# A change to a kernel

A Trainium2 kernel in raw Bass. Each change is traced through the code before it is run; then its result is given, and at the end why.

## The inputs

From the reference program:

~~~python
D_MODEL = 1024
BATCH = 1
SEQ = 256
DEPTH = 2
FOX_HEADS = 8
FOX_HEAD_DIM = 64
MLA_HEADS = 8
MLA_Q_RANK = 256
MLA_KV_RANK = 128
MLA_NOPE_DIM = 64
MLA_ROPE_DIM = 32
MLA_V_DIM = 64
ROPE_THETA = 10000.0
DN_HEADS = 8
DN_HEAD_DIM = 64
DN_CONV_WIDTH = 4
DN_CHUNK = 64
D_FF = 2816
Q_BLOCK = 128
N_BRANCH = 3
NORM_EPS = 1e-6
FOX_WIDTH = FOX_HEADS * FOX_HEAD_DIM
MLA_QK_DIM = MLA_NOPE_DIM + MLA_ROPE_DIM
MLA_WIDTH = MLA_HEADS * MLA_V_DIM
DN_WIDTH = DN_HEADS * DN_HEAD_DIM
IN_WIDTHS = (FOX_WIDTH, FOX_WIDTH, FOX_WIDTH, FOX_HEADS,
             MLA_Q_RANK, MLA_KV_RANK, MLA_ROPE_DIM,
             DN_WIDTH, DN_WIDTH, DN_WIDTH, DN_WIDTH, DN_HEADS, DN_HEADS,
             N_BRANCH * D_MODEL)
N_IN = sum(IN_WIDTHS)
CTX_LEN = 256
GRID_W = 64
HEAD_DIM = 64
AXIS_DIM = HEAD_DIM // 2
ATTN_WIDTH = D_MODEL // 2
N_Q_HEADS = ATTN_WIDTH // HEAD_DIM
N_KV_HEADS = N_Q_HEADS // 4
KV_WIDTH = N_KV_HEADS * HEAD_DIM
FOURIER_WIDTH = D_MODEL // 4
FOURIER_GROUP = 64
def setup_inputs(seed=0):
    out = dict(first_inputs(seed))
    for name, value in second_inputs(seed + 1).items():
        if name != "x":
            out[name + "_2"] = value
    return out
def setup_inputs(seed=0):
    import zlib
    import numpy as np
    out = dict(_drawn_inputs(seed))
    spreads = {}
    factors = {'mla_q_norm': 3.885,
     'ctx_2': 3.888,
     'norm1_g_2': 8.0,
     'norm2_g_2': 4.58,
     'q_norm_g_2': 8.0,
     'k_norm_g_2': 8.0,
     'gmlp_v_g_2': 8.0,
     'b_spatial_2': 8.0}
    for name, (base, spread) in spreads.items():
        noise = np.random.default_rng([zlib.crc32(name.encode()), seed]).standard_normal(out[name].shape)
        drawn = base * np.exp(spread * noise) if base else spread * noise
        out[name] = jnp.asarray(drawn.astype(out[name].dtype))
    for name, factor in factors.items():
        out[name] = (out[name] * factor).astype(out[name].dtype)
    return out
~~~

## The kernel

This version passes the check below. Parts that the changes do not touch are left out, as marked.

~~~python
from contextlib import ExitStack
import numpy as np
import concourse.bass as bass
from concourse import mybir
F32 = mybir.dt.float32
BF16 = mybir.dt.bfloat16
I32 = mybir.dt.int32
ALU = mybir.AluOpType
ACT = mybir.ActivationFunctionType
AX_X = mybir.AxisListType.X
EXP_LN = "natural_log_exp_and_others"
P = 128
# ... lines 13 to 25 left out
CHUNK = 64
# ... lines 27 to 62 left out
def places(groups):
    seen, unit, out = {}, 0, {}
    for n, (name, width, units) in enumerate(groups):
# ... lines 66 to 84 left out
    out, seen, at = {}, {}, 0
# ... lines 86 to 100 left out
def one_order():
    def lin(name, *parts):
# ... lines 103 to 160 left out
    at, out, uses = 0, {}, [0, 0, 0]
    last = 2
    for step in order:
# ... lines 164 to 172 left out
SPOT, SPOTS, SPOT_USES = {}, {}, {}
# ... lines 174 to 176 left out
    SPOT[_s], SPOTS[_s], SPOT_USES[_s] = spots(_order)
# ... lines 178 to 191 left out
class Signal:
    def __init__(self, handle, counts, first=0):
        counts.setdefault("twoa", counts.get("two", 0))
        self.handle, self.counts, self.start, at = handle, counts, {}, first
        for sec, (turns, _) in SECTIONS.items():
            self.start[sec] = at
            at += turns * counts.get(sec, 0)
    def at(self, c, k):
        return self.handle, self.counts.get(c.sec, 0) * c.turn + (self.start[c.sec] + k)
class Place:
    def __init__(self, sec, turn=0):
        self.sec, self.turn = sec, turn
def build(nc, stream, x_in, ctx_in, cond, positions, vec1, vec2, bada, consts, tables, out):
    with ExitStack() as ctx:
        def sb(name, shape, dt=F32):
            return ctx.enter_context(nc.sbuf_tensor(name, shape, dt))
        def sem(name):
            return ctx.enter_context(nc.semaphore(name))
        def signal(name, first=0, **counts):
            return Signal(sem(name), counts, first)
        slot = [sb(f"weights{s}", [P, FULL]) for s in range(SLOTS)]
        xT = sb("residual", [P, KD, T])
        act = sb("normed", [P, KD, T])
        hT = sb("hidden", [P, KF2, T])
        sq = sb("squares", [P, KD, T])
# ... lines 217 to 255 left out
        x_m, inv_t, b_m = mats(sq[:, :, :]), mats(qk_f[:, :, :]), mats(qk_m[:, :, :])
# ... lines 257 to 265 left out
        cond_s, ada_s = k_ctx[:, 0, 0:1, :].rearrange("p a (k j) -> p (a k) j", k=KD), qkv[:, 8:12, :].rearrange(
# ... lines 267 to 278 left out
        prob2, probT2 = probs[:, 0:2048].rearrange("p (b e c) -> p b e c", b=2, e=2), probs[:, 2048:3072].rearrange(
# ... lines 280 to 285 left out
        x_diff = [sq[:, 2 * i:2 * i + 2, :].rearrange("p a (b c) -> p (a b) c", c=P) for i in range(3)]
# ... lines 287 to 292 left out
        lin = ctx.enter_context(nc.psum_tensor("units", [P, 2, 512], F32))
# ... lines 294 to 301 left out
        spot_ready = signal("spot_summed", 1, **SPOTS)
# ... lines 303 to 309 left out
        c1_kept, u2_kept, u4_kept = (signal(f"{n}_kept", **MUS) for n in ("c1", "u2", "u4"))
        c11_made, c21_made = (signal(f"{n}_made", 1, **MUS) for n in ("c11", "c21"))
        c22_made = signal("c22_made", **MUS)
        x_taken = signal("chain_bank_taken", 2, **MUS)
        x_diffs = signal("input_differences_made", one=8, ctx=4, two=4)
        hidden_made = signal("hidden_made", one=2 * FFN_UP, ctx=TWO_UP, two=TWO_UP)
# ... lines 316 to 322 stand in the diff
        final_made = sem("final_norm_made")
        final_squares, final_sums, final_rstd = sem("final_squares_made"), sem("final_squares_summed"), sem("final_rstd_made")
        keys_loaded = sem("second_key_weights_loaded")
        kv_scaled, kv_normed = sem("second_key_input_scaled"), sem("second_key_input_normed")
        normed = signal("tile_normed", one=3 * KD, ctx=2 * KD, two=2 * KD)
        mix_normed = signal("mixer_tile_normed", one=KD)
# ... lines 329 to 359 left out
        cond_here = sem("condition_loaded")
        bias_here = sem("adaln_bias_loaded")
        cond_made = sem("condition_gate_made")
# ... lines 363 to 371 left out
        def unit(c, name, i, part=0):
            if name in UQKV:
                u = GROUP[c.sec]["uqkv", 0][1] + UQKV[name] + part
            else:
                u = GROUP[c.sec][name, i][1] + part
            return u, u % 2
        def taken(c, u):
            return lin_taken[u % 2].at(c, u // 2 + 1)
        def spot_of(c, step, i=0):
            n, s, _ = SPOT[c.sec][step][i]
            return n, spot[:, 2 * s:2 * s + 2, :], s
        def spot_use(c, step, i=0):
            _, s, use = SPOT[c.sec][step][i]
            return spot_taken[s].at(c, use + 1)
        def residual(c):
            return (ctx_res, ctx_rstd) if c.sec == "ctx" else (xT, rstd)
        def main(c):
            return c.sec in ("twoa", "two")
        def key_unit(c, part):
            return unit(c, "out", 1, 2)[0] if part else unit(c, "fg", 0, 2)[0]
# ... lines 392 to 398 stand in the diff
            return (Place("one", c.turn - 1), 2) if c.turn else (Place("load"), 0)
        def ada_units(c, which):
            return ADA_AT if which else ADA_FIRST
        def last_layer(c):
            return c.sec == "one" and c.turn == DEPTH - 1
# ... lines 404 to 422 left out
        def mu_bank(c, which, k):
            return lin[:, (k + 1 + which) % 2 if c.sec == "one" else k % 2, 0:T]
# ... lines 425 to 428 left out
        def _(sp):
# ... lines 430 to 432 left out
            for signal_ in (*lin_taken, *spot_taken, spot_ready, c11_made, c21_made):
                sp.sem_inc(signal_.handle, 1)
            base = 0
            for sec, (turns, groups) in SECTIONS.items():
# ... lines 437 to 441 left out
                last = [u + g[2] for (_, u), g in zip(GROUP[sec].values(), groups)]
# ... lines 443 to 455 left out
                def load_small():
                    sp.dma_start(angle[:, 2, :].bitcast(I32), positions.to_broadcast([P, T])).then_inc(pos_here, 16)
                    sp.dma_start(cst[:, :], consts).then_inc(consts_here, 16)
                    sp.dma_start(cond_s, cond).then_inc(cond_here, 16)
                    sp.dma_start(bias_a, bada).then_inc(bias_here, 16)
                def load(n, start, wait):
# ... lines 462 to 493 left out
                if turns == 1:
                    for n in range(len(groups)):
                        load(n, base, before(Place(sec), n))
                        if (sec, n) == ("twoa", 1):
                            load_keys()
                else:
                    for l in range(turns):
                        for n in range(len(groups)):
                            load(n, l * size + base, before(Place(sec, l), n))
# ... lines 503 to 514 left out
        def _(pool):
            def keep(c, l):
                pool.wait_ge(*spot_use(c, ("kdup", 0)))
                pool.tensor_copy(k_ctx[:, l], keys[:, :, T:]).then_inc(kept.handle, 1)
                pool.wait_ge(*taken(c, unit(c, "kuv", 0, 1)[0]))
# ... lines 520 to 540 left out
            pool.wait_ge(*spot_use(c, ("values", 7)))
            pool.wait_ge(*spot_use(c, ("kvdup", 0)))
            pool.wait_ge(*taken(c, key_unit(c, 1)))
            give(slice(1, 2))
        @block.tensor
        def _(pe):
# ... lines 547 to 550 left out
            def free_unit(c, u, before=0):
                pe.wait_ge(*lin_taken[u % 2].at(c, before + u // 2))
                return lin[:, u % 2, :]
            def free_spot(c, step, i=0):
                _, banks, s = spot_of(c, step, i)
                _, _, use = SPOT[c.sec][step][i]
# ... lines 557 to 569 left out
            def square_sums(c, i):
                banks = free_spot(c, ("sum", i))
                if (c.sec, i) == ("ctx", 2):
                    pe.wait_ge(final_sums, 1)
                    pe.matmul(banks[:, 0, 0:T], ones[:, :], act[:, 0, :], start=True, stop=False)
                    pe.matmul(banks[:, 0, 0:T], ones[:, :], act[:, 1, :], start=False, stop=True
                              ).then_inc(spot_ready.handle, 1)
# ... lines 577 to 587 left out
                if c.sec == "one" or i != 1:
                    mm = pe.matmul(banks[:, 0, 0:T], ones[:, :], ctx_part if context else part[:, :], start=True, stop=not late,
                                   skip_group_check=True)
                for n, kt in enumerate(late):
                    if c.sec == "load":
                        pe.wait_ge(*res_squares.at(c, 2))
# ... lines 594 to 600 stand in the diff
                        pe.wait_ge(*res_squares.at(c, square_base(c, i) + 4))
                    mm = pe.matmul(banks[:, 0, 0:T], ones[:, :], sq[:, kt, :], start=False, stop=(n == len(late) - 1),
                                   skip_group_check=True)
                mm.then_inc(spot_ready.handle, 1)
            def ada_sums(c, i):
                banks = free_spot(c, ("ada", i))
                pe.wait_ge(cond_made, 1)
                pe.wait_ge(*ada_loaded.at(c, 16 * (i + 1)))
                for kt in range(KD):
                    for q in range(4):
                        w = vqv[:, kt * 512:kt * 512 + 512].rearrange("p (m c) -> p m c", m=4)[:, :, 32 * q:32 * q + 32]
                        mm = pe.matmul(banks[32 * q:32 * q + 32, 0, 0:P], cond_s[:, kt, :], w, start=(kt == 0),
                                       stop=(kt == KD - 1))
                mm.then_inc(spot_ready.handle, 1)
            def multiply(c, which):
# ... lines 616 to 629 left out
                def normed_tile(k, kt, tile):
                    if k == 0:
                        whole = kt >= 4 and c.sec == "one" and c.turn and not which
                        pe.wait_ge(*normed.at(c, norms + (KD if whole else kt + 1)))
                    return tile
                def raw(k):
                    n_group = MU_GROUP[c.sec][which] + k
                    opening = (c.sec, c.turn, n_group) == ("one", 0, 0)
# ... lines 638 to 699 left out
            def plain(c, name, i, part):
                u, _ = unit(c, name, i, part)
# ... lines 702 to 730 left out
            def dense_part(c, name, i, part, first, end):
                u, bank = unit(c, name, i, part)
# ... lines 733 to 742 left out
            def latnorm(c):
# ... lines 744 to 747 left out
                pe.matmul(banks[:, 0, T:2 * T], ones[:, :], sq[:, 2, :], start=True, stop=True
                          ).then_inc(spot_ready.handle, 1)
            def rows(c):
# ... lines 751 to 761 left out
                mm.then_inc(spot_ready.handle, 1)
            def head_row(head):
                return cst[ROWA:ROWA + ROWS, ROWA + head:ROWA + head + 1]
            def scores(c, i):
                fox, p = i < PAIRS, i % PAIRS
                banks = free_spot(c, ("scores", i))
                if i == 0:
                    u = unit(c, "fk", 0)[0]
                    pe.wait_ge(*taken(c, u))
                    pe.wait_ge(*taken(c, u + 1))
                if i == PAIRS:
                    u = unit(c, "uk", 0)[0]
                    pe.wait_ge(*taken(c, u))
                    pe.wait_ge(*taken(c, u + 1))
# ... lines 776 to 796 left out
                mm.then_inc(spot_ready.handle, 1)
            def turn(c, i):
# ... lines 799 to 804 left out
                mm.then_inc(spot_ready.handle, 1)
            def values(c, i):
                p, vn = i % PAIRS, vn_f if i < PAIRS else vn_m
                if i % PAIRS == 0:
                    u = unit(c, "fv" if i == 0 else "uv", 0)[0]
                    pe.wait_ge(*taken(c, u))
                    pe.wait_ge(*taken(c, u + 1))
                pe.wait_ge(*spot_use(c, ("turn", i)))
# ... lines 813 to 819 left out
                mm.then_inc(spot_ready.handle, 1)
            def krot(c):
                banks = free_spot(c, ("krot", 0))
                pe.matmul(banks[:, 0, 0:T], rot, lat[:, 3, :], start=True, stop=True).then_inc(spot_ready.handle, 1)
            def qrot(c):
                u = unit(c, "uq", 0)[0]
                pe.wait_ge(*taken(c, u + 2))
                pe.wait_ge(*taken(c, u + 3))
# ... lines 828 to 830 left out
                mm.then_inc(spot_ready.handle, 1)
            def l2(c):
                pe.wait_ge(*squares.at(c, 2))
                for j in range(2):
# ... lines 835 to 838 left out
                    mm.then_inc(spot_ready.handle, 1)
            def spread(c, j):
# ... lines 841 to 846 left out
                mm.then_inc(spot_ready.handle, 1)
            def natural(c, j):
# ... lines 849 to 856 left out
                mm.then_inc(spot_ready.handle, 1)
# ... lines 858 to 871 left out
            def decay(c, t):
# ... lines 873 to 877 left out
                mm.then_inc(spot_ready.handle, 1)
            def pairwise(c, name, rhs, t):
# ... lines 880 to 888 left out
                mm.then_inc(spot_ready.handle, 1)
            def sixteen(banks, t, lhs, rhs, turned=False):
# ... lines 891 to 895 left out
                mm.then_inc(spot_ready.handle, 1)
# ... lines 897 to 919 left out
            def wu(c):
# ... lines 921 to 927 left out
                mm.then_inc(spot_ready.handle, 1)
# ... lines 929 to 933 left out
                mm.then_inc(spot_ready.handle, 1)
            def scan_v(c, k):
# ... lines 936 to 943 left out
                mm.then_inc(spot_ready.handle, 1)
            def scan_s(c, k):
# ... lines 946 to 961 left out
                mm.then_inc(spot_ready.handle, 1)
            def onorm(c):
# ... lines 964 to 967 left out
                mm.then_inc(spot_ready.handle, 1)
# ... lines 969 to 1051 left out
            def scores_two(c, i):
# ... lines 1053 to 1063 left out
                mm.then_inc(spot_ready.handle, 1)
            def turn_two(c, i):
                banks = free_spot(c, ("turn", i))
# ... lines 1067 to 1071 left out
                mm.then_inc(spot_ready.handle, 1)
            def values_two(c, i):
                taken_spot(c, ("turn", i), 0)
                banks = free_spot(c, ("values", i))
                n, first = (4, 0) if main(c) else (2, 2)
                for b in range(n):
                    for e in range(2):
                        mm = pe.matmul(banks[HD * e:HD * e + HD, 0, 0:P], vals[:, first + b, i // 4 * HD:i // 4 * HD + HD],
                                       probT2[:, e, b * P:b * P + P], start=(b == 0), stop=(b == n - 1),
                                       skip_group_check=True)
                mm.then_inc(spot_ready.handle, 1)
            def rest_two(c, step):
                rotated = main(c)
                if step == "qnorm":
                    pe.wait_ge(*squares.at(c, 1))
                    banks = free_spot(c, (step, 0))
                    for b in range(2):
                        mm = pe.matmul(banks[:, b, :], blk, sq[:, 2 * b:2 * b + 2, :], start=True, stop=True)
                elif step == "knorm":
                    pe.wait_ge(*squares.at(c, 1))
                    banks = free_spot(c, (step, 0))
                    mm = pe.matmul(banks[:, 0, 0:T], blk, sq[:, 4, :], start=True, stop=True)
# ... lines 1094 to 1103 left out
                elif step == "rot":
# ... lines 1105 to 1108 left out
                    mm.then_inc(spot_ready.handle, 1)
# ... lines 1110 to 1117 left out
                elif step == "fourier":
                    for t in range(2):
                        pe.wait_ge(*taken(c, unit(c, "fg", 0, t)[0]))
# ... lines 1121 to 1140 left out
                mm.then_inc(spot_ready.handle, 1)
            def out_tile(dst, w, i, m, kt, first, last):
                return pe.matmul(dst[:, m * T:m * T + T], w[:, kt * 512 + (2 * (i % 2) + m) * P:kt * 512 + (2 * (i % 2) + m + 1) * P],
                                 o_att[:, kt, :], start=first, stop=last, skip_group_check=True)
            def early(c, n):
                w = group(c, "out", 0)
                for i, kt in EARLY[n]:
                    if kt == 4:
                        dst = free_unit(c, unit(c, "out", 0, i)[0])
                        taken_spot(c, ("mix", 0), 0)
                    else:
                        dst = lin[:, unit(c, "out", 0, i)[1], :]
                        if kt == 6:
# ... lines 1154 to 1165 stand in the diff
                        mm = out_tile(lin[:, bank, :], w, i, m, 3, False, True)
                else:
# ... lines 1168 to 1173 stand in the diff
                    if step == "sum":
                        square_sums(c, i)
                    elif step == "lin":
                        plain_two(c, *i)
                    elif step in ("scores", "turn", "values", "out", "early"):
                        {"scores": scores_two, "turn": turn_two, "values": values_two, "out": out_two,
# ... lines 1180 to 1201 left out
        def _(act_e):
            e_ = act_e
            def activate(dst, src, func, **kw):
                return nc.scalar.activation(dst, src, func, **kw)
            def wait_spot(c, step, i=0):
                n, banks, s = spot_of(c, step, i)
                e_.wait_ge(*spot_ready.at(c, n + 1))
                return banks, spot_taken[s].handle
            def wait_unit(c, u, before=0):
                e_.wait_ge(*lin_ready.at(c, before + u + 1))
                return lin[:, u % 2, :], lin_taken[u % 2].handle
# ... lines 1213 to 1216 left out
            def square_piece(c, k):
                e_.drain()
                e_.wait_ge(*taken(c, pieces(c)[k]))
                activate(sq[:, 2 * k:2 * k + 2, :], residual(c)[0][:, 2 * k:2 * k + 2, :], ACT.Square
                         ).then_inc(res_squares.handle, 1)
            def res_root(c, i, here=False):
# ... lines 1223 to 1225 left out
                root(ctx_rstd if last_layer(c) and i == 2 else residual(c)[1][:, :], banks[:, 0, 0:T], 1.0 / D, free).then_inc(res_rstd.handle, 1)
# ... lines 1227 to 1231 left out
            def load_ada(c, i):
                if i == ADAS:
                    e_.wait_ge(*merged_made.at(c, 4))
                elif i:
                    e_.wait_ge(*spot_ready.at(c, SPOT["one"]["ada", i - 1][0][0] + 1))
                elif c.turn:
                    last_ada = SPOT["one"]["ada", 2 * ADAS - 1][0][0]
                    e_.wait_ge(*spot_ready.at(Place("one", c.turn - 1), last_ada + 1))
                places_, size = STREAM["one"]
                e_.dma_start(vqv[:, :], stream[bass.ds(c.turn * size + places_["ada", i], P * FULL)].rearrange(
                    "(p w) -> p w", p=P)).then_inc(ada_loaded.handle, 16)
            def multiply(c, which):
# ... lines 1244 to 1251 left out
                    second_keys(c, "klin", 1)
                    shifts(c, 1, range(4, KD))
                elif c.sec != "one":
                    shifts(c, 1)
                if not (c.sec == "one" and which):
# ... lines 1257 to 1265 stand in the diff
                    if (c.sec, k) == ("ctx", NEXT_NORM + 1):
                        shifts(Place("twoa"), 0, range(4))
# ... lines 1268 to 1273 stand in the diff
                        keep_c1(k + 1)
                    if c.sec == "one" and k in ada_units(c, which) and (which or k != ada_units(c, which)[-1]):
                        i = ADAS * which + ada_units(c, which).index(k) + 1
                        if i < 2 * ADAS:
                            load_ada(c, i)
                        elif not last_layer(c):
                            load_ada(Place("one", c.turn + 1), 0)
                    if (c.sec, c.turn, which, k) == ("one", 0, 0, 0):
                        load_ada(c, 0)
                    if (c.sec, c.turn, which, k) == ("one", 0, 0, ROTARY_AT + 2):
                        rotary()
                    if (c.sec, k) == ("ctx", FINAL_AT + 1):
                        e_.wait_ge(final_made, KD)
                        for half in (slice(0, 4), slice(4, KD)):
                            activate(act[:, half, :], xT[:, half, :], ACT.Square).then_inc(final_squares, 1)
# ... lines 1289 to 1294 left out
                    if last_layer(c) and which and k == CONTEXT_AT:
                        e_.wait_ge(ctx_here, 16)
                        for half in (slice(0, 4), slice(4, KD)):
                            activate(act[:, half, :], ctx_res[:, half, :], ACT.Square).then_inc(ctx_squares, 1)
                    if k < up:
                        if c.sec == "one":
                            e_.wait_ge(*gate_scaled.at(c, 2 * (up * which + k) + 2))
                            activate(sg[:, 1, :], sg[:, 1, :], ACT.Silu).then_inc(gate_made.handle, 1)
                        else:
# ... lines 1304 to 1306 left out
                            activate(hT[:, 4 * k:4 * k + 2, P:T], two_halves(sg[:, 1, :]), ACT.Square
                                     ).then_inc(gate_made.handle, 1)
                    if k == up + downs and c.sec != "two":
                        e_.wait_ge(*x_taken.at(c, base + up + downs))
                        activate(sq[:, 0:4, :], residual(c)[0][:, 0:4, :], ACT.Square).then_inc(res_squares.handle, 1)
# ... lines 1312 to 1316 left out
                activate(sq[:, 6:8, :], residual(c)[0][:, 6:8, :], ACT.Square).then_inc(res_squares.handle, 1)
                e_.wait_ge(*x_taken.at(c, base + count))
                activate(sq[:, 4:6, :], residual(c)[0][:, 4:6, :], ACT.Square).then_inc(res_squares.handle, 1)
# ... lines 1320 to 1327 left out
            def plain(c, name, part):
                u = unit(c, name, 0, part)[0]
# ... lines 1330 to 1353 left out
            def lat_squares(c):
                u = unit(c, "lat", 0)[0]
                e_.wait_ge(*taken(c, u))
                e_.wait_ge(*taken(c, u + 1))
                activate(sq[:, 0:3, :], lat[:, 0:3, :], ACT.Square).then_inc(squares.handle, 1)
# ... lines 1359 to 1376 left out
            def scores(c, i):
                banks, free = wait_spot(c, ("scores", i))
                e_.wait_ge(*max_made.at(c, i + 1))
                if i >= 2:
                    e_.wait_ge(*spot_ready.at(c, SPOT[c.sec]["turn", i - 2][0][0] + 1))
                for e in range(2):
                    for t, cols_ in enumerate((slice(0, P), slice(P, P + T))):
                        ins = activate(prob[:, i % 2, e, cols_], banks[:, e, cols_], ACT.Exp,
                                       bias=mx[:, i % 2, t, e:e + 1], accum_out=rs[:, i % 2, t, e:e + 1])
                ins.then_inc(free, 1)
            def turn(c, i):
                if i >= 2:
                    e_.wait_ge(*spot_ready.at(c, SPOT[c.sec]["values", i - 2][0][0] + 1))
                banks, free = wait_spot(c, ("turn", i))
                activate(probT[:, i % 2, :, :], banks[:, :, 0:384], ACT.Copy).then_inc(free, 1)
            def silu_qk(c):
                e_.wait_ge(*conv_done.at(c, 1))
                activate(qkv[:, 0:8, :], qkv[:, 0:8, :], ACT.Silu)
            def qk_squares(c):
                activate(sq[:, :, :], qkv[:, 0:8, :], ACT.Square).then_inc(squares.handle, 1)
            def silu_v(c):
                e_.wait_ge(*conv_done.at(c, 2))
                activate(qkv[:, 8:12, :], qkv[:, 8:12, :], ACT.Silu)
                e_.preload_act_table_set(EXP_LN)
            def l2(c):
                for j in range(2):
                    banks, free = wait_spot(c, ("l2", 0), j)
                    dst = sq[:, 4 * j:4 * j + 4, :].rearrange("p (b a) t -> p b (a t)", b=2)
# ... lines 1405 to 1415 left out
            def onorm(c):
                e_.wait_ge(*spot_use(c, ("scan_s", CHUNKS - 1)))
                activate(sq[:, 0:4, :], o_dn, ACT.Square).then_inc(squares.handle, 1)
                e_.preload_act_table_set(EXP_LN)
                banks, free = wait_spot(c, ("onorm", 0))
                root(sq[:, 4:8, :].rearrange("p (b a) t -> p b (a t)", b=2), banks, 1.0 / HD, free
                     ).then_inc(rstds.handle, 1)
            def gate(c, i):
                u = unit(c, "gate", i // 2, i % 2)[0]
                src, free = wait_unit(c, u)
                if i >= 2:
                    e_.wait_ge(*taken(c, unit(c, "br", (i - 2) // 2, i % 2)[0]))
                else:
                    e_.wait_ge(*spot_ready.at(c, SPOT[c.sec]["values", PAIRS - 1][0][0] + 1))
                for m in range(2):
                    col = V_BGATE + 2 * i + m
                    ins = activate(gt[:, i % 2, m, :], src[:, m * T:m * T + T], ACT.Sigmoid, bias=vec[:, col:col + 1])
                ins.then_inc(free, 1)
            def mixer(c):
                for step, i in MIXER:
# ... lines 1436 to 1443 left out
                    elif step == "lin":
# ... lines 1445 to 1450 left out
                    elif step == "level":
                        for t in range(TT):
                            copy_mats(c, ("level", i), t, x_m, t)
                        if i == 5:
                            activate(zs, zs, ACT.Silu).then_inc(z_made.handle, 1)
                    elif step == "evac":
                        plain(c, *i)
                    elif step in ("scores", "turn", "decay", "gate"):
                        {"scores": scores, "turn": turn, "decay": decay, "gate": gate}[step](c, i)
# ... lines 1460 to 1467 left out
            def second_keys(c, step, i):
# ... lines 1469 to 1478 left out
                elif step == "ksquare":
                    activate(k_sq, k_raw, ACT.Square).then_inc(squares.handle, 1)
# ... lines 1481 to 1487 left out
            def lin_two(c, name, part):
                if name == "q":
                    return
                u = unit(c, name, 0, part)[0]
# ... lines 1492 to 1503 left out
            def scores_two(c, i):
# ... lines 1505 to 1507 left out
                if i >= 2:
                    e_.wait_ge(*spot_ready.at(c, SPOT[c.sec]["turn", i - 2][0][0] + 1))
                for e in range(2):
                    ins = activate(prob2[:, i % 2, e, 0:n], banks[:, e, 0:n], ACT.Exp,
                                   bias=mx[:, i % 2, 0, e:e + 1], accum_out=rs[:, i % 2, 0, e:e + 1])
                ins.then_inc(free, 1)
            def rest_two(c, step):
                if step == "squares":
                    for part in range(2):
                        e_.wait_ge(*taken(c, unit(c, "q", 0, part)[0]))
                    activate(sq[:, 0:5, :], qk_m[:, 0:5, :], ACT.Square).then_inc(squares.handle, 1)
                elif step == "qnorm":
                    e_.preload_act_table_set(EXP_LN)
                    banks, free = wait_spot(c, (step, 0))
                    root(sq[:, 0:4, :].rearrange("p (b a) t -> p b (a t)", b=2), banks, 1.0 / HD, free
                         ).then_inc(rstds.handle, 1)
                elif step == "knorm":
                    banks, free = wait_spot(c, (step, 0))
                    root(sq[:, 4, :], banks[:, 0, 0:T], 1.0 / HD, free).then_inc(rstds.handle, 1)
# ... lines 1527 to 1539 left out
            def two(c, order):
                for step, i in order:
# ... lines 1542 to 1544 left out
                        if c.sec == "ctx":
                            res_root(Place("cload"), 0, True)
                    elif step == "csum":
                        res_root(Place("ctx"), 1)
                    elif (step, i) == ("klin", 1):
                        continue
# ... lines 1551 to 1563 stand in the diff
                        banks, free = wait_spot(c, ("turn", i))
                        n = 2 * T if main(c) else T
                        activate(probT2[:, :, 0:n], banks[:, :, 0:n], ACT.Copy).then_inc(free, 1)
                    else:
                        rest_two(c, step)
                multiply(c, 0)
            e_.wait_ge(x_here, 16)
            for half in (slice(0, 4), slice(4, KD)):
                activate(sq[:, half, :], xT[:, half, :], ACT.Square).then_inc(res_squares.handle, 1)
# ... lines 1573 to 1582 left out
        def _(ve):
            def wait_spot(c, step, i=0):
                n, banks, s = spot_of(c, step, i)
                ve.wait_ge(*spot_ready.at(c, n + 1))
                return banks, spot_taken[s].handle
            def wait_unit(c, u, before=0):
                ve.wait_ge(*lin_ready.at(c, before + u + 1))
                return lin[:, u % 2, :], lin_taken[u % 2].handle
# ... lines 1591 to 1600 left out
            def add_squares(c, i, k):
                for kt in range(max(2 * k, 1), 2 * k + 2):
                    ve.drain()
                    if kt == max(2 * k, 1):
                        ve.wait_ge(*res_squares.at(c, square_base(c, i) + k + 1))
                    ins = ve.tensor_tensor(part[:, :], sq[:, 0, :] if kt == 1 else part[:, :], sq[:, kt, :], ALU.add)
                if k == (2 if c.sec == "one" else 1):
                    ins.then_inc(res_sums.handle, 1)
            def add_four(c, i):
                ve.wait_ge(*res_squares.at(c, (0 if c.sec == "load" else square_base(c, i)) + 1))
                ve.tensor_tensor(sq[:, 0:2, :], sq[:, 0:2, :], sq[:, 2:4, :], ALU.add)
                ve.drain()
                ve.tensor_tensor(part[:, :], sq[:, 0, :], sq[:, 1, :], ALU.add).then_inc(res_sums.handle, 1)
            def ada_bias(c, i):
                banks, free = wait_spot(c, ("ada", i))
                ve.wait_ge(bias_here, 16)
                m = bass.ds(c.turn * (4 * ADA_TURN) + 4 * i, 4)
# ... lines 1618 to 1659 left out
            def multiply(c, which):
# ... lines 1661 to 1664 left out
                next_layer = Place("one", c.turn + 1) if first and which and not last_layer(c) else None
                res = residual(c)[0]
# ... lines 1667 to 1676 left out
                def add_to(tiles, tok, src, m0):
# ... lines 1678 to 1680 left out
                    for m in range(tiles):
                        ins = ve.scalar_tensor_tensor(res[:, m0 + m, tok], src[:, m, :], cur_of[c.sec][:, 40 + m0 + m:41 + m0 + m],
                                                      res[:, m0 + m, tok], ALU.mult, ALU.add)
                    return ins
# ... lines 1685 to 1689 left out
                if first and which == 0 and c.turn == 0:
# ... lines 1691 to 1693 left out
                    add_four(Place("load"), 0)
# ... lines 1695 to 1717 left out
                for k in range(count):
# ... lines 1719 to 1748 left out
                    if k >= up:
                        ve.drain()
                        ins = add_to(2, slice(0, T), c2, m0 + 2)
                        if k == count - 1:
                            ins.then_inc(low_made.handle, 1)
# ... lines 1754 to 1851 left out
            def latnorm(c):
                ve.memset(conv_in[:, :, 0:TAPS - 1], 0.0)
                ve.wait_ge(*rstds.at(c, 1))
                for j in range(3):
                    ins = ve.scalar_tensor_tensor(latn[:, j, :], lat[:, j, :], vec[:, V_QN + j:V_QN + j + 1],
                                                  sg[:, j // 2, :], ALU.mult, ALU.mult)
                ins.then_inc(lat_made.handle, 1)
# ... lines 1859 to 1902 left out
            def scores(c, i):
                banks, _ = wait_spot(c, ("scores", i))
                for t, cols_ in enumerate((slice(0, P), slice(P, P + T))):
                    ins = ve.tensor_reduce(mx[:, i % 2, t, :], banks[:, :, cols_], AX_X, ALU.max, negate=True)
                ins.then_inc(max_made.handle, 1)
            def normalise(c, i):
# ... lines 1909 to 1911 left out
                for t, cols_ in enumerate((slice(0, P), slice(P, P + T))):
                    keys = cols_.stop - cols_.start
                    ins = ve.tensor_tensor(prob[:, i % 2, :, cols_], prob[:, i % 2, :, cols_],
                                           rs[:, i % 2, t, :].unsqueeze(2).to_broadcast([P, 2, keys]), ALU.mult)
                ins.then_inc(prob_made.handle, 1)
            def values(c, i):
                banks, free = wait_spot(c, ("values", i))
                ve.tensor_copy(o_att[:, i, :], banks[:, 0, 0:T]).then_inc(free, 1)
            def conv(c, name, tap):
# ... lines 1921 to 1923 left out
                ve.wait_ge(*taken(c, u))
                ve.wait_ge(*taken(c, u + 1))
                for m in tiles:
                    w = vec[:, V_TAP + 12 * tap + m:V_TAP + 12 * tap + m + 1]
                    src = conv_in[:, m, tap:tap + T]
                    if tap == 0:
                        ins = ve.tensor_scalar(qkv[:, m, :], src, w, None, ALU.mult)
                    else:
                        ins = ve.scalar_tensor_tensor(qkv[:, m, :], src, w, qkv[:, m, :], ALU.mult, ALU.add)
                if tap == TAPS - 1 and name != "convq":
                    ins.then_inc(conv_done.handle, 1)
            def l2(c):
# ... lines 1936 to 1938 left out
                ve.tensor_tensor(qkv[:, 4:8, :], qkv[:, 4:8, :], sq[:, 4:8, :], ALU.mult).then_inc(l2_made.handle, 1)
# ... lines 1940 to 2001 left out
            def scan_s(c, k):
                banks, free = wait_spot(c, ("scan_s", k))
                ins = ve.tensor_copy(o_dn[:, :, k * CHUNK:(k + 1) * CHUNK],
                                     banks[:, 0, 0:T].rearrange("p (a i) -> p a i", a=PAIRS))
                if k == CHUNKS - 1:
                    ins.then_inc(free, 1)
# ... lines 2008 to 2022 left out
            def branch(c, i):
                u, g = unit(c, "br", i // 2, i % 2)[0], unit(c, "gate", i // 2, i % 2)[0]
                src, free = wait_unit(c, u)
                ve.wait_ge(*taken(c, g))
# ... lines 2027 to 2029 left out
                else:
# ... lines 2031 to 2033 left out
                    ins = ve.tensor_tensor(dst, dst, tmp, ALU.add)
                    if i >= 8:
                        ins.then_inc(merged_made.handle, 1)
# ... lines 2037 to 2040 left out
            def mix_out(c, i):
                src, free = wait_unit(c, unit(c, "out", i // 2, i % 2)[0])
# ... lines 2043 to 2051 left out
            def mixer(c):
                for step, i in MIXER:
# ... lines 2054 to 2056 left out
                    elif step == "lin":
# ... lines 2058 to 2066 left out
                    elif (step, i) in (("spread", 0), ("natural", 0)):
                        continue
# ... lines 2069 to 2071 left out
                    elif step in ("scores", "soft", "values", "level", "scan_v", "scan_s", "br", "bv", "out"):
                        {"scores": scores, "soft": normalise, "values": values, "level": level, "scan_v": scan_v, "scan_s": scan_s,
# ... lines 2074 to 2080 left out
            def norm_two(c, i, tiles=range(KD)):
                (res, root), now = residual(c), cur_of[c.sec]
# ... lines 2083 to 2108 left out
            def rest_two(c, step):
                if step == "knorm":
                    ve.wait_ge(*rstds.at(c, 1))
                    ve.scalar_tensor_tensor(qk_m[:, 0:4, :], qk_m[:, 0:4, :], vec_b[:, W_QG:W_QG + 1],
                                            sq[:, 0:4, :], ALU.mult, ALU.mult)
                    ve.wait_ge(*rstds.at(c, 2))
                    ve.scalar_tensor_tensor(qk_m[:, 4, :], qk_m[:, 4, :], vec_b[:, W_KG:W_KG + 1], sq[:, 4, :],
                                            ALU.mult, ALU.mult)
                    ve.drain().then_inc(qk_scaled.handle, 1)
                elif step == "gsum":
                    for t in range(TT):
                        ve.wait_ge(*taken(c, unit(c, "fg", 0, t)[0]))
# ... lines 2121 to 2145 left out
                elif step == "spatial":
                    banks, free = wait_spot(c, (step, 0))
                    for m in range(2):
                        ins = ve.scalar_tensor_tensor(
# ... lines 2150 to 2154 left out
                    ins.then_inc(free, 1)
# ... lines 2156 to 2159 left out
            def two_pass(c, order):
                n = 2 * T if main(c) else T
                for step, i in order:
# ... lines 2163 to 2165 left out
                    elif step == "lin" and i[0] == "q":
                        src, free = wait_unit(c, unit(c, "q", 0, i[1])[0])
# ... lines 2168 to 2170 left out
                        ve.tensor_reduce(mx[:, i % 2, 0, :], banks[:, :, 0:n], AX_X, ALU.max, negate=True
                                         ).then_inc(max_made.handle, 1)
                    elif step == "soft":
                        ve.wait_ge(*spot_use(c, ("scores", i)))
                        ve.reciprocal(rs[:, i % 2, 0, :], rs[:, i % 2, 0, :])
                        ve.drain()
# ... lines 2177 to 2194 stand in the diff
                    elif step in ("knormed", "kvnorm"):
                        second_keys(c, step)
                    elif step == "sum":
                        continue
                    else:
# ... lines 2200 to 2219 left out
        both = np.stack([gu[:, :FF].reshape(D, GU_GROUPS, 256), gu[:, FF:].reshape(D, GU_GROUPS, 256)], 2)
# ... lines 2221 to 2250 left out
    for at, name in ((V_FFN1, "ffn1_norm"), (V_MIX, "mix_norm"), (V_FFN2, "ffn2_norm"), (V_BGATE, "b_gate"),
                     (V_QN, "mla_q_norm"), (V_KVN, "mla_kv_norm")):
# ... lines 2253 to 2276 left out
    for at in (0, 16, 64, 80):
# ... lines 2278 to 2295 left out
    at = np.stack([n // 64, n % 64]).astype(np.float32)
    both = (at[:, None, :] * inv[None, :, None]).repeat(2, 0).reshape(2, 2, 16, T).reshape(HD, T)
# ... lines 2298 to 2319 left out
    two = [pack_two(i, l) for l in range(DEPTH)]
# ... lines 2321 to 2342 left out
~~~

## The check

Each version is built for the chip and then run in the instruction-level simulator with its race detector on. The run must end, and the outputs must be finite and agree with the reference within bounds. A version can fail by a data race, a semaphore race, a deadlock, NaN or inf, wrong values, a read of memory that it has not written, or a refusal by the build. The simulator fills memory that was never written with NaN and refuses most reads of bytes that still belong to an earlier tile.

## Change 1, to the kernel above

~~~diff
--- before.py
+++ after.py
@@ -316,7 +316,9 @@
         low_made = signal("low_tiles_made", one=2, ctx=1, two=1)
         squares = signal("squares_made", one=3, ctx=1, twoa=2, two=1)
         rstds = signal("rstd_made", one=4, ctx=3, twoa=4, two=3)
-        res_squares = signal("residual_squares_made", load=2, one=10, ctx=7, two=7)
+        res_squares = signal("residual_squares_made", load=2, one=10, ctx=8, two=8)
+        out_half = signal("first_half_of_last_output_ready", ctx=1, two=1)
+        half_added = signal("first_half_of_last_output_added", ctx=1, two=1)
         res_sums = signal("residual_squares_summed", load=1, one=3, cload=1, ctx=2, two=2)
         res_rstd = signal("residual_rstd_made", load=1, one=3, cload=1, ctx=2, two=2)
         scaled = signal("tile_scaled", ctx=2 * KD, two=2 * KD)
@@ -392,7 +394,7 @@
         def pieces(c):
             return [unit(c, "out", k // 2, k % 2)[0] for k in range(4)]
         def square_base(c, i):
-            return (0, 3, 7)[i] if c.sec == "one" else (0, 4)[i]
+            return (0, 3, 7)[i] if c.sec == "one" else (0, 5)[i]
         def input_sum(c, which):
             if which:
                 return c, 1
@@ -594,7 +596,7 @@
                     elif c.sec == "cload":
                         pe.wait_ge(*res_squares.at(Place("one", DEPTH - 1), 9 + n // 2))
                     elif late[0] == 4:
-                        pe.wait_ge(*res_squares.at(c, square_base(c, i) + 3 + n // 2))
+                        pe.wait_ge(*res_squares.at(c, square_base(c, i) + (3, 3, 4, 5)[n]))
                     elif len(late) == 4:
                         pe.wait_ge(*res_squares.at(c, square_base(c, i) + 2 + n // 2))
                     else:
@@ -1154,12 +1156,13 @@
                             pe.wait_ge(*mix_made.at(c, 1))
                         if kt < 4:
                             taken_spot(c, ("values", 2 * kt + 1), 0)
-                    for m in range(2):
+                    for m in range(1 if (n, i, kt) == (7, 1, 2) else 2):
                         out_tile(dst, w, i, m, kt, kt == 4 and m == 0, False)
             def out_two(c, i):
                 u, bank = unit(c, "out", i // 2, i % 2)
                 w = group(c, "out", i // 2)
                 if i == 0:
+                    out_tile(lin[:, unit(c, "out", 0, 1)[1], :], w, 1, 1, 2, False, False)
                     taken_spot(c, ("values", 7), 0)
                 if i < 2:
                     for m in range(2):
@@ -1168,6 +1171,8 @@
                     dst = free_unit(c, u)
                     for m in range(2):
                         mm = product(dst[:, m * T:m * T + T], w, KD, 512, (2 * (i % 2) + m) * P, o_att)
+                        if (i, m) == (3, 0):
+                            mm.then_inc(out_half.handle, 1)
                 mm.then_inc(lin_ready.handle, 1)
             def two(c, order):
                 for step, i in order:
@@ -1257,9 +1262,6 @@
                     keep_c1(0)
                 if c.sec == "one" and not which:
                     res_root(*input_sum(c, which))
-                    if c.turn == 0:
-                        e_.wait_ge(cond_here, 16)
-                        activate(cond_s, cond_s, ACT.Silu).then_inc(cond_made, 1)
                 for k in range(count):
                     e_.wait_ge(*p6_done.at(c, base + k + 1))
                     activate(u2s[k % 2], mu_bank(c, which, k), ACT.Copy).then_inc(u2_kept.handle, 1)
@@ -1268,6 +1270,9 @@
                     if k < up and c.sec == "one":
                         e_.wait_ge(*gate_scaled.at(c, 2 * (up * which + k) + 1))
                         activate(sg[:, 0, :], sg[:, 0, :], ACT.Silu).then_inc(gate_made.handle, 1)
+                        if (c.turn, which, k) == (0, 0, 1):
+                            e_.wait_ge(cond_here, 16)
+                            activate(cond_s, cond_s, ACT.Silu).then_inc(cond_made, 1)
                     e_.wait_ge(*p5_done.at(c, base + k + 1))
                     activate(u4s[k % 2], mu_bank(c, which, k), ACT.Copy).then_inc(u4_kept.handle, 1)
                     if k + 1 < count:
@@ -1551,13 +1556,21 @@
                     elif step in ("knormed", "klin", "ksquare", "kvnorm", "kvdup"):
                         second_keys(c, step, i)
                     elif step == "sum":
-                        for k in range(4):
+                        for k in range(3):
                             square_piece(c, k)
+                        for kt in (6, 7):
+                            if kt == 6:
+                                e_.wait_ge(*half_added.at(c, 1))
+                            else:
+                                e_.wait_ge(*taken(c, pieces(c)[3]))
+                            activate(sq[:, kt, :], residual(c)[0][:, kt, :], ACT.Square).then_inc(res_squares.handle, 1)
                         res_root(c, 0)
                     elif step == "lin":
                         lin_two(c, *i)
                     elif step == "scores":
                         scores_two(c, i)
+                    elif (step, i) == ("turn", 6):
+                        continue
                     elif step == "turn":
                         if i:
                             e_.wait_ge(*spot_ready.at(c, SPOT[c.sec]["values", i - 1][0][0] + 1))
@@ -2177,18 +2190,28 @@
                         ve.tensor_tensor(prob2[:, i % 2, :, 0:n], prob2[:, i % 2, :, 0:n],
                                          rs[:, i % 2, 0, :].unsqueeze(2).to_broadcast([P, 2, n]), ALU.mult
                                          ).then_inc(prob_made.handle, 1)
+                    elif (step, i) == ("turn", 6):
+                        ve.wait_ge(*spot_ready.at(c, SPOT[c.sec]["values", i - 1][0][0] + 1))
+                        banks, free = wait_spot(c, ("turn", i))
+                        ve.tensor_copy(probT2[:, :, 0:n], banks[:, :, 0:n]).then_inc(free, 1)
                     elif step == "values":
                         banks, free = wait_spot(c, ("values", i))
                         ve.tensor_copy(o_att[:, i // 2, i % 2 * P:i % 2 * P + P], banks[:, 0, 0:P]).then_inc(free, 1)
                     elif step == "out":
                         if i == 3:
                             early_sums(c, 0, 0)
-                        src, free = wait_unit(c, unit(c, "out", i // 2, i % 2)[0])
+                        src, free = lin[:, unit(c, "out", i // 2, i % 2)[1], :], None
                         res = residual(c)[0]
                         for m in range(2):
+                            if (i, m) == (3, 0):
+                                ve.wait_ge(*out_half.at(c, 1))
+                            else:
+                                src, free = wait_unit(c, unit(c, "out", i // 2, i % 2)[0])
                             ins = ve.scalar_tensor_tensor(res[:, 2 * i + m, :], src[:, m * T:m * T + T],
                                                           cur_of[c.sec][:, 16 + 2 * i + m:17 + 2 * i + m], res[:, 2 * i + m, :],
                                                           ALU.mult, ALU.add)
+                            if (i, m) == (3, 0):
+                                ins.then_inc(half_added.handle, 1)
                         ins.then_inc(free, 1)
                         if i in (1, 2):
                             add_squares(c, 0, i - 1)
~~~

### Trace

1. The diff, in order.
 - Signals: `res_squares` goes from 7 to 8 for ctx and two. `out_half` and `half_added` are new, one count each for ctx and two (twoa by `setdefault`).
 - `square_base`: the second base becomes 5.
 - PE `square_sums`: the wait offsets for `late[0] == 4` become (3, 3, 4, 5).
 - PE `early`: tile (7, 1, 2) issues only m = 0.
 - PE `out_two`: the m = 1 tile is issued at i = 0. For i = 3, the m = 0 product increments `out_half`.
 - ACT `multiply`: the Silu of `cond_s` moves from before the loop to k = 1 of the first layer.
 - ACT `two`: "sum" becomes three pieces plus squares of tiles 6 and 7. ("turn", 6) is skipped.
 - VE `two_pass`: ("turn", 6) copies into `probT2`. "out" with i = 3 and m = 0 waits on `out_half`, reads half of a `lin` bank and increments `half_added`.

2. `res_squares` counts. ACT increments once for each of pieces 0, 1 and 2, then once each for kt = 6 and kt = 7, which makes 5. The later squares of `multiply` bring 3 more (0:4, 6:8, 4:6), so 5 + 3 = 8. That matches the declared 8, and the old 4 + 3 = 7 matches the old value. PE with late tiles 4, 5, 6, 7 waits for base + 3, + 3, + 4, + 5. Tiles 4 and 5 come from piece 2 (count 3), tile 6 is count 4 and tile 7 is count 5. `add_squares` uses base + k + 1 for k = 0, 1, which are pieces 0 and 1. For i = 1 the base is 5 and the first following square is count 6. The counts agree.

3. Do the squares of tiles 6 and 7 read finished residuals? Tile 6 is written by VE at (3, 0), and that instruction increments `half_added`. ACT waits on it before reading `residual(c)[0][:, 6, :]`. Tile 7 is written at (3, 1), whose increment goes to `lin_taken`. ACT waits on `taken(c, pieces(c)[3])`. Both reads are ordered after their writes. The old piece 3 had an `e_.drain()` that the new code lacks, but pieces 0 to 2 write sq tiles 0:6 and the new squares write tiles 6 and 7, so nothing is read back here. Earlier users of sq tiles 6:8 stand partly in omitted lines.

4. The turn 6 hand-over. VE waits for spot_ready of values 5, so PE has finished reading the old `probT2`. It then waits for turn 6 and copies, incrementing `spot_taken`. PE's `values_two` waits on `taken_spot(c, ("turn", i), 0)`, whose count VE now supplies. ACT's turn 7 waits for spot_ready of values 6, which PE issues only after that hand-over, so its overwrite is ordered behind VE's write and PE's read. VE may read PSUM and write SBUF. The slot's semaphore now has two incrementing engines, as it had before the change, but PE takes the slot again only after the earlier free, so the increments are chained. Does an earlier branch of `two_pass` swallow "turn"? Its lines 2163 to 2165 are left out. No printed line does.

5. Output tile (1, 2). For the m = 1 columns the tile with kt = 2 moves out of `early(c, 7)` to the head of `out_two(c, 0)`. It goes to the same bank `unit(c, "out", 0, 1)[1]` with start False. The closing kt = 3 tile for that unit is issued later, at i = 1, and ends the group. The `values` 5 input was already waited for at kt = 2 in `early`, on the same queue. The start flag was given at kt = 4, m = 0, and clears the bank's bits once, after which the m = 1 columns overwrite and then accumulate. Whether EARLY[7] holds (1, 2) is left out. If it does, each product is added once.

6. The moved Silu. The removed block holds `wait_ge(cond_here, 16)`, and the wait travels with it. `ada_sums` waits for `cond_made`, so the read stays ordered. Could PE wait for `cond_made` before giving ACT what it needs to reach the Silu in k = 1? `load_ada(c, 0)` is issued at the end of k = 0. The values of ADA_FIRST and the PE place of `ada_sums` are left out, so no cycle can be shown. A first use at a later k would leave ample room.

7. The new half hand-over. Is there a cycle? VE at (3, 0) waits for `out_half`, which PE gives after the m = 0 product, with no need of VE in between beyond the earlier `free_unit`. At (3, 1) VE waits for the unit's `lin_ready`. ACT waits for `half_added`, then for `taken`. Each wait points at work that is already released, and each signal has one incrementing engine. No cycle and no semaphore race appears in this exchange.

8. Which banks are touched meanwhile? `lin` is [P, 2, 512] in F32, so `lin[:, b, :]` is 512 × 4 = 2048 bytes per partition, exactly one bank. With T = 256, m = 0 fills columns 0:256 (bytes 0 to 1023) and m = 1 fills 256:512 (bytes 1024 to 2047) of the same bank, on all 128 partitions. The sequence is: PE finishes m = 0 and increments `out_half`; VE passes `wait_ge(*out_half.at(c, 1))` and its `scalar_tensor_tensor` reads `src[:, 0:T]`; PE has no wait between m = 0 and m = 1 and goes straight on with `product(dst[:, T:2T], ...)`.

9. Do disjoint columns close this? Byte by byte the accesses are disjoint, and `out_half` rides on the last m = 0 matmul, so the data read is complete. The Trainium skill's PSUM page rules differently: a TensorE write and a VectorE read on one bank × 32-partition quadrant at the same time raise `PSUM_COLLISION`, disjoint columns included, and the guard must be by bank. Its measured runs show colliding reads returning wrong data. All four quadrants are shared here.

10. Does some line order the two? The previous code read only after `wait_unit`, that is after both products. The new read at (3, 0) is ordered only after m = 0. The m = 1 matmuls wait neither for `half_added` nor for anything else from VE. They are queued directly behind m = 0 and stream 256 columns each, while the VE read of 256 fp32 columns takes a few hundred ns. If VE is already waiting, the two meet in the bank. If VE is late, the overlap may be missed in time, but it is still unordered.

11. Accumulation bits: if `product` starts its first matmul with start True, it clears bits over the whole bank, those of the finished m = 0 columns too. Data stays, and no matmul adds to m = 0 again, so values do not suffer from this alone. The clear does make the m = 1 start touch the whole bank beside VE's read.

12. Weighing. Counts, squares, the turn hand-over and the visible parts of the tile move hold. The open places (EARLY, ADA_FIRST, the branch order in `two_pass`) give no printed fault. The one fault the printed lines establish is the VE read of one half of a bank beside PE writes to its other half, in ctx and again in the main passes. It should be met first in ctx at output 3, as a PSUM bank conflict. The remaining doubt is whether the detector compares banks or only bytes. With a byte-only comparison the version would pass.

Verdict before the run: it fails with a data race (chance of passing: 38 in 100).

### Result

The version failed with a data race.

~~~text
PsumBankConflict: PSUM bank conflict (core 0): DVE READ(units) and the earlier PE WRITE(units) both use PSUM bank 1, partitions 0-31, and nothing orders them: the earlier instruction is PE instruction #7221 and engine DVE is only synchronized with PE instructions through #7213.
Prior Instruction I-9325 :  PE Matmult out=[dt.float32@units_set+768:[[1024, 128], [1, 256]]] in=[dt.float32@hidden_set+7936:[[8192, 128], [1, 256]], dt.float32@weights1_set+3968:[[4096, 128], [1, 128]]] start_tensor_calc=False stop_tensor_calc=True tile_size=(128, 128) tile_position=(0, 0)  update:S[unit_summed]++1
Current Instruction I-19890 : DVE TensorScalarPtr wait:S[first_half_of_last_output_ready]>=1 out=[dt.float32@conv_in_set+2560:[[3108, 128], [1, 256]]] in=[dt.float32@units_set+512:[[1024, 128], [1, 256]], dt.float32@modulation_of_pass_set+22:[[48, 128], [1, 1]], dt.float32@conv_in_set+2560:[[3108, 128], [1, 256]]] op0=AluOpType.mult reverse0=False op1=AluOpType.add reverse1=False apply_transpose=False is_tensor_scalar_addr=False is_scalar_tensor_tensor=True is_tensor_tensor_scan=False negate_second_output=False  update:S[first_half_of_last_output_added]++1
~~~

## Trying a fix

Steps 8 to 10 found this. The DVE read at `units_set+512` is m = 0; PE #7221 at +768 is the eighth m = 1 matmul after #7213, which gave `out_half`. Both use bank 1. PE must wait for `half_added` before m = 1, which keeps the early hand-over.

~~~diff
--- before.py
+++ after.py
@@ -1174,4 +1174,5 @@
                         if (i, m) == (3, 0):
                             mm.then_inc(out_half.handle, 1)
+                            pe.wait_ge(*half_added.at(c, 1))
                 mm.then_inc(lin_ready.handle, 1)
             def two(c, order):
~~~

Every m = 1 write now follows the VE read of m = 0, and VE's second read already waits for the unit. Counts stay unchanged. The new risk is a cycle: VE must pass `add_squares` and the left-out `early_sums` without PE work after m = 0. The printed waits point to earlier outputs, so a cycle is unlikely. A later fault, hidden so far in the main passes or the moved Silu, remains possible. Chance of passing: 83 in 100.

The patched version passed the check.

The run bears out the conflict and shows that no second fault that the check can find was hidden behind it; the patched version was not run on a chip. The patch cures the fault, but gives up the overlap of the m = 1 product with DVE's first addition. "PE must wait" is too strong: reading after both products would also serve. That #7213 gave `out_half`, and that `early_sums` closes no cycle, rested on left-out lines.

## Why change 1 failed

The deciding rule is on the Trainium skill's PSUM page: two engines need ordering per bank × quadrant, even at disjoint columns. Before the change, `wait_unit` stood ahead of the m loop, so DVE read neither half until the second product had raised `lin_ready`.

The result on a chip would be harmed if the two overlap: that page measured a PSUM_COLLISION error and wrong data in colliding reads. This kernel was not run on a chip.

The trace in hindsight. The verdict before the run was right. Steps 8 to 10 decided it. Step 7 has one loose claim, "each signal has one incrementing engine": `lin_taken` is also incremented by SP at the start (`sp.sem_inc`) and is handed out as `free` by ACT's `wait_unit`. Step 4 miscounts in the same way when it says the slot's semaphore "now has two incrementing engines": the same SP loop also increments every `spot_taken`. Step 2 counts three later squares for both ctx and two, but the printed 0:4 square is guarded by `c.sec != "two"`, and what two does instead is not printed. Step 6 puts `load_ada(c, 0)` at the end of k = 0, but the `Silu` of `sg[:, 1, :]` for that k stands after it. Nothing in this failure hangs on any of these. Step 11 is conditional on the left-out body of `product`; steps 4, 5 and 6 rest partly on left-out lines. The result settles the doubt in step 12: the detector compares banks. The residual operand lies in `conv_in_set`, likely the ctx residual, as step 12 expected. The patched version keeps `out_half`, the turn 6 copy, the moved tile, the new counts and the moved Silu, so those doubts close for the simulator.

To carry over. When a change lets one engine read or write part of a PSUM bank earlier, check whether another engine may still read or write any part of the same 2 KiB bank on the same quadrants. Here a semaphore on the first product ordered its own writes before the read, but not the later writes to the other half of the bank.
